# Attention score and output pipeline reworked around one-bank PSUM tiles: chunked stick-breaking scan, deferred value products, new PSUM tag split, and rebalanced filler jobs

A Trainium2 kernel in Tile, reviewed for correctness before it was run.

## The reference

~~~python
import jax, jax.numpy as jnp
from jax import lax
import numpy as np
D_MODEL = 1024
BATCH = 1
SEQ = 1024
DEPTH = 1
CHUNK = 64
Q_BLOCK = 128
POOL_WIDTH = D_MODEL // 2
POOL_WINDOWS = (2, 4, 8, 16)
N_POOL_GROUPS = len(POOL_WINDOWS)
POOL_GROUP = POOL_WIDTH // N_POOL_GROUPS
SB_HEAD_DIM = 64
SB_HEADS = (D_MODEL // 2) // SB_HEAD_DIM
SB_WIDTH = SB_HEADS * SB_HEAD_DIM
IN_WIDTH = POOL_WIDTH + 3 * SB_WIDTH
N_BRANCHES = 2
D_FF = 4 * D_MODEL
RMS_EPS = 1e-6
kernel_name = "hybrid_pool_stickbreak_block"
def rmsnorm(x, gain):
    xf = x.astype(jnp.float32)
    y = xf * lax.rsqrt(jnp.mean(xf * xf, axis=-1, keepdims=True) + RMS_EPS)
    return (y * gain.astype(jnp.float32)).astype(x.dtype)
def multiscale_pool(u, w_pool_mix, pool_scale):
    S = u.shape[1]
    uf = u.astype(jnp.float32)
    cs = jnp.concatenate([jnp.zeros_like(uf[:, :1]), jnp.cumsum(uf, axis=1)], axis=1)
    hi = jnp.arange(S) + 1
    outs = []
    for g, w in enumerate(POOL_WINDOWS):
        c0, c1 = g * POOL_GROUP, (g + 1) * POOL_GROUP
        lo = jnp.maximum(hi - w, 0)
        csg = cs[:, :, c0:c1]
        win_sum = csg[:, hi] - csg[:, lo]
        count = (hi - lo).astype(jnp.float32)[None, :, None]
        pooled = win_sum / count - uf[:, :, c0:c1]
        outs.append(jnp.einsum('bsc,cd->bsd', pooled.astype(u.dtype), w_pool_mix[g]))
    y = jnp.concatenate(outs, axis=-1)
    return y * pool_scale
def stick_breaking_attention(q, k, v):
    S = q.shape[2]
    scale = SB_HEAD_DIM ** -0.5
    outs = []
    for blk in range(S // Q_BLOCK):
        t0, t1 = blk * Q_BLOCK, (blk + 1) * Q_BLOCK
        qb, kb, vb = q[:, :, t0:t1], k[:, :, :t1], v[:, :, :t1]
        z = jnp.einsum('bhqd,bhkd->bhqk', qb, kb).astype(jnp.float32) * scale
        mask = jnp.arange(t1)[None, :] < jnp.arange(t0, t1)[:, None]
        log_1mb = jnp.where(mask, jax.nn.log_sigmoid(-z), 0.0)
        tail = lax.cumsum(log_1mb, axis=3, reverse=True) - log_1mb
        attn = jnp.where(mask, jnp.exp(jax.nn.log_sigmoid(z) + tail), 0.0)
        outs.append(jnp.einsum('bhqk,bhkd->bhqd', attn.astype(vb.dtype), vb))
    return jnp.concatenate(outs, axis=2)
def setup_inputs(seed: int = 0) -> dict:
    key = jax.random.key(seed)
    ks = jax.random.split(key, 20)
    f32 = jnp.float32
    nrm = lambda k, shape, fan_in: jax.random.normal(k, shape, f32) * (fan_in ** -0.5)
    gain = lambda k, n: 1.0 + 0.02 * jax.random.normal(k, (n,), f32)
    return {
        "x": jax.random.normal(ks[0], (BATCH, SEQ, D_MODEL), f32),
        "g_pre_mix": gain(ks[1], D_MODEL),
        "w_in": nrm(ks[2], (D_MODEL, IN_WIDTH), D_MODEL),
        "w_pool_mix": nrm(ks[3], (N_POOL_GROUPS, POOL_GROUP, POOL_GROUP), POOL_GROUP),
        "pool_scale": gain(ks[4], POOL_WIDTH),
        "w_br_pool": nrm(ks[5], (POOL_WIDTH, D_MODEL), POOL_WIDTH),
        "w_br_sb": nrm(ks[6], (SB_WIDTH, D_MODEL), SB_WIDTH),
        "w_gate": nrm(ks[7], (D_MODEL, N_BRANCHES * D_MODEL), D_MODEL),
        "b_gate": 0.01 * jax.random.normal(ks[8], (N_BRANCHES * D_MODEL,), f32),
        "w_out": nrm(ks[9], (D_MODEL, D_MODEL), D_MODEL),
        "g_post_mix": gain(ks[10], D_MODEL),
        "g_pre_mlp": gain(ks[11], D_MODEL),
        "w_up": nrm(ks[12], (D_MODEL, D_FF), D_MODEL),
        "w_down": nrm(ks[13], (D_FF, D_MODEL), D_FF),
        "g_post_mlp": gain(ks[14], D_MODEL),
    }
def reference(x, g_pre_mix, w_in, w_pool_mix, pool_scale, w_br_pool, w_br_sb,
              w_gate, b_gate, w_out, g_post_mix, g_pre_mlp, w_up, w_down, g_post_mlp):
    B, S, _ = x.shape
    for _layer in range(DEPTH):
        h = rmsnorm(x, g_pre_mix)
        proj = jnp.einsum('bsd,de->bse', h, w_in)
        u_pool = proj[..., :POOL_WIDTH]
        qkv = proj[..., POOL_WIDTH:].reshape(B, S, 3, SB_HEADS, SB_HEAD_DIM)
        q, k, v = (jnp.transpose(qkv[:, :, i], (0, 2, 1, 3)) for i in range(3))
        y_pool = jnp.einsum('bsc,cd->bsd', multiscale_pool(u_pool, w_pool_mix, pool_scale), w_br_pool)
        o_sb = stick_breaking_attention(q, k, v)
        o_sb = jnp.transpose(o_sb, (0, 2, 1, 3)).reshape(B, S, SB_WIDTH)
        y_sb = jnp.einsum('bsc,cd->bsd', o_sb, w_br_sb)
        gates = jax.nn.sigmoid(jnp.einsum('bsd,de->bse', h, w_gate) + b_gate)
        merged = gates[..., :D_MODEL] * y_pool + gates[..., D_MODEL:] * y_sb
        mix = jnp.einsum('bsd,de->bse', merged, w_out)
        x = x + rmsnorm(mix, g_post_mix)
        h2 = rmsnorm(x, g_pre_mlp)
        a = jnp.square(jax.nn.relu(jnp.einsum('bsd,df->bsf', h2, w_up)))
        ff = jnp.einsum('bsf,fd->bsd', a, w_down)
        x = x + rmsnorm(ff, g_post_mlp)
    return x
_drawn_inputs = setup_inputs
def setup_inputs(seed=0):
    import zlib
    import numpy as np
    out = dict(_drawn_inputs(seed))
    spreads = {}
    factors = {'g_pre_mix': 3.071,
     'pool_scale': 13.29,
     'b_gate': 23.428,
     'g_post_mix': 10.557,
     'g_pre_mlp': 37.414,
     'g_post_mlp': 60.537}
    for name, (base, spread) in spreads.items():
        noise = np.random.default_rng([zlib.crc32(name.encode()), seed]).standard_normal(out[name].shape)
        drawn = base * np.exp(spread * noise) if base else spread * noise
        out[name] = __import__('jax').numpy.asarray(drawn.astype(out[name].dtype))
    for name, factor in factors.items():
        out[name] = (out[name] * factor).astype(out[name].dtype)
    return out
~~~

## The kernel before

This version passed the check below.

Parts that the change does not touch are left out, as marked.

~~~python
import contextlib
import itertools
import concourse.bass as bass
import concourse.tile as tile
from concourse import mybir
F32 = mybir.dt.float32
F32R = mybir.dt.float32r
BF16 = mybir.dt.bfloat16
AF = mybir.ActivationFunctionType
ALU = mybir.AluOpType
PSUM = bass.MemoryType.PSUM
DRAM = bass.MemoryType.DRAM
VS = 33
LAG = 4
P = 128
H = 512
NK = 8
EPS = 1e-6
TABLES = "natural_log_exp_and_others"
N_U, N_QK, N_V, N_G, N_BR, N_OUT, N_UP, N_DN = 4, 8, 4, 16, 8, 8, 32, 32
O_U = 0
O_QK = O_U + N_U
O_V = O_QK + N_QK
O_G = O_V + N_V
O_BR = O_G + N_G
O_OUT = O_BR + N_BR
O_UP = O_OUT + N_OUT
O_DN = O_UP + N_UP
N_W = O_DN + N_DN
V_PRE_MIX, V_POST_MIX, V_PRE_MLP, V_POST_MLP, V_PSC, V_BG, N_VEC = 0, 8, 16, 24, 32, 36, 52
class Block:
    def __init__(self, tc, x, w, wmix, vec, eye, eyeb, maskb, rcnt, out):
# ... lines 33 to 38 left out
        self.side, self.side_at, self.steps = None, None, 0
        self.pin = False
        self.cut = 1024
        self.marks = []
    def prep(self, key, g, pieces=(), load=None, stash=None):
        nc = self.nc
        raw = self.wp.tile([P, 1024], F32, name="wraw", tag="wraw", bufs=2)
        if stash is None:
            hi = self.wp.tile([P, 1024], F32R, name="whi", tag="whi", bufs=3)
            lo = self.wp.tile([P, 1024], F32R, name="wlo", tag="wlo", bufs=3)
        else:
            t = self.hp.tile([P, 2, 1024], F32R, name="stash", tag=stash)
            hi, lo = t[:, 0, :], t[:, 1, :]
        edges = [0] + list(pieces) + [1024]
        for a, b in zip(edges, edges[1:]):
            c = slice(a, b)
            nc.sync.dma_start(raw[:, c], self.w[g][:, c])
            if load is not None:
                load()
            n = min(b - a, self.cut)
            for i in range(a, b, n):
                c = slice(i, i + n)
                nc.scalar.copy(hi[:, c], raw[:, c])
                self.last_lo = nc.vector.tensor_sub(lo[:, c], raw[:, c], hi[:, c].bitcast(F32)).ins
        self.prepped[key] = (hi, lo)
    def weights(self, key, ahead=1):
        i = self.order_at[key]
        while self.next_prep <= min(i + ahead, len(self.order) - 1):
            self.prep(*self.order[self.next_prep])
            self.next_prep += 1
# ... lines 69 to 72 left out
    def set_order(self, order):
        self.order = order
        self.order_at = {o[0]: i for i, o in enumerate(order)}
        assert len(self.order_at) == len(order)
    def mm3(self, ps, terms, first=True, last=True):
        nc = self.nc
        n = len(terms)
        for i, (wh, wl, rh, rl) in enumerate(terms):
            if self.pin and len(self.marks) >= LAG:
                with self.tc.issue_after(self.marks[-LAG].ins):
                    nc.tensor.matmul(ps, wh, rh, start=first and i == 0, stop=False)
            else:
                nc.tensor.matmul(ps, wh, rh, start=first and i == 0, stop=False)
            nc.tensor.matmul(ps, wh, rl, start=False, stop=False)
            nc.tensor.matmul(ps, wl, rh, start=False, stop=last and i == n - 1)
    def dense_steps(self, ps, wt, rhs, c0=0, cn=H):
        wh, wl = wt
        rh, rl = rhs
        for k in range(NK):
            a, b, c = slice(k * P, k * P + P), slice(c0, c0 + cn), (k == 0, k == NK - 1)
            self.mm3(ps, [(wh[:, a], wl[:, a], rh[:, k, b], rl[:, k, b])], *c)
            self.tick()
# ... lines 95 to 101 left out
    def tick(self):
        self.steps += 1
        while self.side_at is not None and self.steps >= self.side_at:
            self.side_at = next(self.side, None)
    def finish_side(self):
        while self.side_at is not None:
            self.side_at = next(self.side, None)
    def rstd(self, ms, pool, tmp, n=H, bufs=2, out=None, b=None):
        nc = self.nc
        y = out if out is not None else pool.tile([P, H], F32, name="ny", tag="ny", bufs=bufs)[:, :n]
        b = b if b is not None else pool.tile([P, H], F32, name="nb", tag=tmp[0], bufs=tmp[1])[:, :n]
        if self.table_inst is not None:
            with self.tc.issue_after(self.table_inst):
                nc.scalar.activation(y, ms, AF.Ln, bias=self.eps)
        else:
            nc.scalar.activation(y, ms, AF.Ln, bias=self.eps)
        nc.scalar.activation(y, y, AF.Exp, scale=-0.5)
        nc.vector.scalar_tensor_tensor(out=b, in0=ms, scalar=EPS, in1=y, op0=ALU.add, op1=ALU.mult)
        nc.vector.tensor_mul(b, b, y)
        nc.vector.scalar_tensor_tensor(out=y, in0=b, scalar=-3.0, in1=y, op0=ALU.add, op1=ALU.mult)
        return y
    def split_gain(self, src, gain, r, hi, lo, pool):
        nc = self.nc
        n = src.shape[-1]
        f = pool.tile([P, H], F32, name="nf", tag="nf", bufs=4)[:, :n]
        nc.vector.scalar_tensor_tensor(out=f, in0=src, scalar=gain, in1=r, op0=ALU.mult, op1=ALU.mult)
        nc.scalar.copy(hi, f)
        nc.vector.tensor_sub(lo, f, hi.bitcast(F32))
    def build(self):
# ... lines 131 to 134 left out
        self.fill = {
            -1: [("g", 0)],
            0: [("g", 8), ("g", 1)],
            1: [("q", 1), ("k", 1), ("g", 9)],
            2: [("g", 2), ("g", 10), ("v", 0, 12)],
            3: [("q", 2), ("k", 2), ("v", 12, 32)],
            4: [("g", 3), ("g", 11)],
            5: [("q", 3), ("k", 3), ("g", 4)],
            6: [("g", 12), ("g", 5), ("g", 13)],
            7: [("g", 6), ("g", 14), ("g", 7)],
            8: [("g", 15)],
        }
        order += [(("v", 0, j), O_V + j) for j in range(2)]
        for h in range(-1, 9):
            for f in self.fill[h]:
                if f[0] == "v":
                    if f[1] == 0:
                        order += [(("v", 1, j), O_V + 2 + j) for j in range(2)]
                elif f[0] == "g":
                    if f[-1] != 1 or len(f) == 2:
                        order.append((f[:2], O_G + f[1]))
                else:
                    order.append((f, O_QK + 2 * f[1] + (f[0] == "k")))
        order += [(("br", e), O_BR + e) for e in range(8)]
        kept = {3: "t2_hi", 4: "t2_lo"}
# ... lines 160 to 163 left out
        cp = tc.alloc_tile_pool(name="const", bufs=1, side="left")
        self.wp = tc.alloc_tile_pool(name="weights", bufs=1, side="left")
        self.big = tc.alloc_tile_pool(name="big", bufs=1, side="left")
        dp = tc.alloc_tile_pool(name="scratch", bufs=1, space=DRAM)
        self.gscr = [dp.tile([P, 1024], F32, name=f"gscr{i}") for i in range(16)]
        self.yscr = [[dp.tile([P, 1024], F32R, name=f"yscr{i}_{j}") for j in range(2)] for i in range(4)]
        self.pscr = [[dp.tile([P, 4, H], F32, name=f"pscr{i}_{j}") for i in range(4)] for j in range(2)]
        self.ascr = [[dp.tile([P, 4, H], F32, name=f"ascr{f}_{h}") for h in range(2)] for f in range(8)]
        self.tscr = [dp.tile([P, 4, H], F32, name=f"tscr{f}") for f in range(4)]
        self.wscr = [[dp.tile([P, 4, 512], F32, name=f"wscr{n}_{q}") for q in range(4)] for n in range(4)]
        self.wsums = self.weight_sums()
        self.xscr = [[dp.tile([P, H], F32, name=f"xscr{h}_{e}") for e in range(8)] for h in range(2)]
        self.vt = cp.tile([P, N_VEC], F32, name="vt")
        nc.scalar.preload_act_table_set(TABLES)
        self.ones = cp.tile([P, P], F32, name="ones")
        nc.vector.memset(self.ones, 1.0 / 1024.0)
        self.one1 = cp.tile([P, 1], F32, name="one1")
        nc.vector.memset(self.one1, 1.0)
        self.eps = cp.tile([P, 1], F32, name="eps")
        nc.vector.memset(self.eps, EPS)
        self.gn = cp.tile([P, 32], F32, name="gn")
        self.eye = cp.tile([P, P], F32, name="eye")
        self.past = cp.tile([P, 1024], mybir.dt.uint8, name="past")
        self.rcnt = cp.tile([P, 16], F32, name="rcnt")
        self.rp = tc.alloc_tile_pool(name="row", bufs=1, side="left")
        self.rb = [self.rp.tile([P, H], F32, name=f"rb{h}") for h in range(2)]
        self.rcol = cp.tile([P, NK], F32, name="rcol")
        edge = tc.alloc_tile_pool(name="edge", bufs=1, side="right")
        self.edge = edge.tile([P, 24], F32, name="edge")
        self.dps = tc.alloc_tile_pool(name="att_d", bufs=2, space=PSUM)
        self.zps = tc.alloc_tile_pool(name="att_z", bufs=1, space=PSUM)
# ... lines 195 to 201 left out
    def phase_in(self):
        tc, nc = self.tc, self.nc
        pa = tc.alloc_tile_pool(name="in_a", bufs=1, side="right")
        xs = [pa.tile([P, NK, H], F32, name=f"x{h}") for h in range(2)]
# ... lines 206 to 208 left out
        for g in range(3):
            pool, tag, n = (self.wp, "wraw", 2) if g < 2 else (pa, "uraw", 1)
            us.append((
                pool.tile([P, 1024], F32, name="wraw", tag=tag, bufs=n),
                self.wp.tile([P, 1024], F32R, name="whi", tag="whi", bufs=3),
                self.wp.tile([P, 1024], F32R, name="wlo", tag="wlo", bufs=3),
# ... lines 215 to 219 left out
        for g in range(3):
            load_w(nc.gpsimd, g, 0, 256)
        load(0, 0, 1)
        nc.sync.dma_start(self.vt, self.vec)
        nc.vector.tensor_scalar(out=self.gn, in0=self.vt[:, 0:32], scalar1=-0.5, scalar2=None, op0=ALU.mult)
        load(0, 1, 1)
        load_w(nc.sync, 0, 256, 512)
# ... lines 227 to 243 left out
        past = pa.tile([P, 1024], F32, name="past")
        nc.gpsimd.memset(past, 1.0)
        nc.gpsimd.affine_select(
            out=past, in_=past, pattern=[[1, 1024]], compare_op=ALU.is_ge, fill=0.0, base=P - 1024,
            channel_multiplier=-1,
        )
        nc.gpsimd.tensor_copy(self.past, past)
        zero = pa.tile([P, H], BF16, name="zero")
        nc.vector.memset(zero, 0.0)
        idle = self.zps.tile([P, H], F32, name="idle", tag="o", bufs=1)
        for _ in range(9):
            nc.tensor.matmul(idle, zero[:, :P], zero, start=True, stop=True)
        self.hT = []
        accs = []
        for h in range(2):
            hi = self.big.tile([P, NK, H], F32R, name=f"hT_hi{h}", tag=f"big_hi{h}")
            lo = self.big.tile([P, NK, H], F32R, name=f"hT_lo{h}", tag=f"big_lo{h}")
            self.hT.append((hi, lo))
            acc = pa.tile([P, H], F32, name="acc", bufs=2)
            accs.append(acc)
            for k in range(NK):
                g = self.gn[:, k : k + 1]
                nc.scalar.activation(hi[:, k, :], xs[h][:, k, :], AF.Copy, scale=g)
                nc.vector.scalar_tensor_tensor(
                    out=lo[:, k, :], in0=xs[h][:, k, :], scalar=g, in1=hi[:, k, :].bitcast(F32),
                    op0=ALU.mult, op1=ALU.subtract,
                )
            for k in range(NK):
                sq = pa.tile([P, H], F32, name="sq", bufs=3) if k else acc
                nc.scalar.activation(sq, xs[h][:, k, :], AF.Square)
                if k:
                    nc.vector.tensor_add(acc, acc, sq)
        def stats(h):
            ms = self.zps.tile([P, H], F32, name="ms", tag="at" if h == 0 else "o", bufs=1)
            nc.tensor.matmul(ms, self.ones, accs[h], start=True, stop=True)
            self.rstd(ms, pa, ("sq", 3), out=self.rb[h])
            rt = self.zps.tile([P, H], F32, name="rt", tag="at", bufs=1)
            for j in range(4):
                nc.tensor.transpose(rt[:, j * P : j * P + P], self.rb[h][:, j * P : j * P + P], self.eye)
            nc.vector.tensor_copy(
                self.rcol[:, 4 * h : 4 * h + 4].rearrange("p (j o) -> p j o", o=1),
                rt.rearrange("p (j o) -> p j o", o=P)[:, :, 0:1],
            )
        z0 = self.zps.tile([P, 1024], F32, name="zu0", tag="z", bufs=2)
        z1 = self.zps.tile([P, 1024], F32, name="zu1", tag="z", bufs=2)
        d2 = [self.dps.tile([P, H], F32, name="du", tag="d") for _ in range(2)]
        dst = [d2] + [[z[:, h * H : h * H + H] for h in range(2)] for z in (z0, z1)]
        gens = [self.dense_steps(dst[g][0], self.weights(("u", g), 0), self.hT[0]) for g in range(3)]
        for k in range(NK):
            for g in gens:
# ... lines 294 to 303 left out
        for g in range(3):
            if g == 0:
                self.beside(stats_side())
            self.dense(dst[g][1], self.weights(("u", g), 1), self.hT[1])
        self.finish_side()
        pa.release()
        kw = dict(side="right", reuse_waits="tile")
        self.op = tc.alloc_tile_pool(name="oT", bufs=1, **kw)
        self.qp = tc.alloc_tile_pool(name="qk", bufs=1, **kw)
        self.vp = tc.alloc_tile_pool(name="v", bufs=1, **kw)
        pb = tc.alloc_tile_pool(name="in_b", bufs=1, **kw)
        self.sp = pb
        self.qk, self.v = {}, {}
        def u_out(g, ps):
            if g not in us:
                us[g] = self.op.tile([P, 1024], F32, name=f"u{g}", tag=f"oT{g}")
            for h, d in ps:
                nc.vector.tensor_mul(us[g][:, h * H : h * H + H], d, self.rb[h])
        wm = pb.tile([P, 4, P], F32, name="wm", tag="win", bufs=3)
        nc.sync.dma_start(wm, self.wmix)
        wmh = pb.tile([P, 4, P], F32R, name="wmh")
        wml = pb.tile([P, 4, P], F32R, name="wml")
        nc.scalar.copy(wmh, wm)
        nc.vector.tensor_sub(wml, wm, wmh.bitcast(F32))
        def pool_group(g):
            u = us[g]
            cur = u
            for i in range(g + 1):
                sh = 1 << i
                nxt = pb.tile([P, 1024], F32, name="win", tag="win", bufs=3)
# ... lines 334 to 337 left out
            nc.vector.scalar_tensor_tensor(
                out=cur[:, w:], in0=cur[:, w:], scalar=1.0 / w, in1=u[:, w:], op0=ALU.mult, op1=ALU.subtract
            )
            nc.vector.tensor_mul(cur[:, :w], cur[:, :w], self.rcnt[:, :w])
            nc.vector.tensor_sub(cur[:, :w], cur[:, :w], u[:, :w])
            return cur
        def pool_mix(g, cur):
            sc = self.vt[:, V_PSC + g : V_PSC + g + 1]
            yl = us[g]
            ph = pb.tile([P, 1024], F32R, name="ph")
            pq = pb.tile([P, 1024], F32R, name="pq")
            nc.scalar.copy(ph, cur)
            nc.vector.tensor_sub(pq, cur, ph.bitcast(F32))
            for h in range(2):
                c = slice(h * H, h * H + H)
                d = self.zps.tile([P, H], F32, name="dm", tag=("o", "at")[h], bufs=1)
                self.mm3(d, [(wmh[:, g, :], wml[:, g, :], ph[:, c], pq[:, c])])
                nc.scalar.activation(cur[:, c].bitcast(F32R), d, AF.Copy, scale=sc)
                nc.vector.scalar_tensor_tensor(
                    out=yl[:, c].bitcast(F32R), in0=d, scalar=sc, in1=cur[:, c], op0=ALU.mult, op1=ALU.subtract
                )
            for t, scr in zip((cur, yl), self.yscr[g]):
                nc.gpsimd.dma_start(scr.bitcast(F32), t)
        u_out(0, list(enumerate(dst[0])))
        pooled = [pool_group(0)]
        u_out(1, list(enumerate(dst[1])))
        for h in range(2):
            d = self.dps.tile([P, H], F32, name="du", tag="d")
            self.dense(d, self.weights(("u", 3)), self.hT[h])
            u_out(3, [(h, d)])
            if h == 0:
                pool_mix(0, pooled[0])
                pooled.append(pool_group(1))
                u_out(2, list(enumerate(dst[2])))
        self.run(self.job_qk("q", 0, 0))
        pool_mix(1, pooled[1])
        pooled.append(pool_group(2))
        self.run(self.job_qk("q", 0, 1))
        pool_mix(2, pooled[2])
        pooled.append(pool_group(3))
        self.run(self.job_qk("k", 0, 0))
        pool_mix(3, pooled[3])
# ... lines 380 to 384 left out
    def job_qk(self, kind, p, h):
        nc = self.nc
        d = self.dps.tile([P, H], F32, name="dqk", tag="d")
        if (kind, p) not in self.qk:
            self.qk[(kind, p)] = [
                self.qp.tile([P, 1024], F32R, name=f"{kind}{2 * p + i}", tag=kind, bufs=3) for i in range(2)
# ... lines 391 to 393 left out
        sc = 0.125 if kind == "q" else 1.0
        c = slice(h * H, h * H + H)
        s = self.sp.tile([P, H], F32, name="qs", tag="gs", bufs=2)
        nc.vector.scalar_tensor_tensor(out=s, in0=d, scalar=sc, in1=self.rb[h], op0=ALU.mult, op1=ALU.mult)
        for i in range(2):
            b, o = 64 * i, 64 - 64 * i
            nc.scalar.copy(ts[i][b : b + 64, c], s[b : b + 64, :])
            nc.vector.tensor_sub(ts[i][o : o + 64, c], s[b : b + 64, :], ts[i][b : b + 64, c].bitcast(F32))
        if kind == "q" and h == 1:
            sw = []
            for i in range(2):
                s = self.qp.tile([P, 1024], F32R, name=f"qs{2 * p + i}", tag="qs", bufs=3)
                for a in (0, 64):
                    nc.sync.dma_start(s[a : a + 64, :].bitcast(F32), ts[i][64 - a : 128 - a, :].bitcast(F32))
                sw.append(s)
            self.qk[("qs", p)] = sw
    def job_v(self, grp):
        nc = self.nc
        w = [self.weights(("v", grp, j), 1 - j) for j in range(2)]
        for t in (7, 6, 5, 4, 3, 2, 1, 0):
            d = self.dps.tile([P, H], F32, name="dv", tag="d")
            h, c = t // 4, (t % 4) * P
            rh, rl = self.hT[h]
            for k in range(NK):
                wh, wl = w[k // 4]
                b = slice((k % 4) * 256, (k % 4) * 256 + 256)
                self.mm3(
                    d[:, :256], [(rh[:, k, c : c + P], rl[:, k, c : c + P], wh[:, b], wl[:, b])], k == 0, k == NK - 1
# ... lines 422 to 424 left out
            v = self.vp.tile([P, 4, P], F32R, name=f"v{grp}_{t}", tag="v", bufs=11)
            dd = d[:, :256].rearrange("p (h x) -> p h x", h=4)
            r = self.rcol[:, t : t + 1]
            nc.scalar.activation(v[:, :, 0:64], dd, AF.Copy, scale=r)
            nc.vector.scalar_tensor_tensor(
                out=v[:, :, 64:128], in0=dd, scalar=r, in1=v[:, :, 0:64].bitcast(F32), op0=ALU.mult, op1=ALU.subtract
            )
            self.v[(grp, t)] = v
    def job_gate(self, i, h):
        nc = self.nc
        d = self.dps.tile([P, H], F32, name="dg", tag="d")
        yield from self.dense_steps(d, self.weights(("g", i)), self.hT[h])
        s = self.sp.tile([P, H], F32, name="gs", tag="gs", bufs=2)
        nc.vector.tensor_mul(s, d, self.rb[h])
        self.after = nc.scalar.activation(s, s, AF.Sigmoid, bias=self.vt[:, V_BG + i : V_BG + i + 1])
        out = nc.gpsimd.dma_start(self.gscr[i][:, h * H : h * H + H], s)
        with self.tc.issue_after(out.ins):
            next(self.wsums)
    def fillers(self, h):
        out = []
        for f in self.fill[h]:
            if f[0] == "v":
                if f[1] == 0:
                    self.vg = self.job_v(1)
                out.append([self.vg, f[2] - f[1], f[2] == 32])
            elif f[0] == "g":
                out += [[self.job_gate(f[1], hf), 8, True] for hf in f[2:] or range(2)]
            else:
                out += [[self.job_qk(f[0], f[1], hf), 8, True] for hf in range(2)]
        return out
    def att_scores(self, h, i):
        nc = self.nc
        p, j = h // 2, h % 2
        q, qs, k = self.qk[("q", p)][j], self.qk[("qs", p)][j], self.qk[("k", p)][j]
        w = (i + 1) * P
        z = self.zps.tile([P, 1024], F32, name="z", tag="z", bufs=2)
        pieces = [(0, max(256, min(H, w)))]
        if w > H:
            pieces.append((H, max(256, w - H)))
        tt = slice(i * P, i * P + P)
        for c, n in pieces:
            m = nc.tensor.matmul(z[:, c : c + n], q[:, tt], k[:, c : c + n], start=True, stop=False)
            if c == 0:
                self.marks.append(m)
            nc.tensor.matmul(z[:, c : c + n], qs[:, tt], k[:, c : c + n], start=False, stop=True)
        odd = i // 2 % 2
        tl = self.tp.tile([P, 1024 if odd else 768], F32, name="T", tag=f"T{odd}", bufs=2)
        f = self.tp.tile([P, 1024], F32, name="F", tag="F", bufs=1)
        nc.scalar.activation(tl[:, :w], z[:, :w], AF.Sigmoid)
        nc.scalar.activation(f[:, :w], z[:, :w], AF.Sigmoid, scale=-1.0)
        fr = f[:, w - 1 :: -1]
        nc.gpsimd.affine_select(
            out=tl[:, w - P : w], in_=tl[:, w - P : w], pattern=[[-1, P]], compare_op=ALU.is_gt, fill=0.0, base=0,
            channel_multiplier=1,
        )
        past = self.past[:, 1024 - w :][:, ::-1]
        nc.vector.tensor_tensor_scan(fr, fr, past, 1.0, ALU.mult, ALU.max)
        nc.vector.tensor_mul(tl[:, : w - 1], tl[:, : w - 1], f[:, 1:w])
        return tl
    def att_out(self, h, g, a):
        nc = self.nc
        o = self.zps.tile([P, 256], F32, name="o", tag="o", bufs=1)
        hd = (h % 4) * P
        for m in range(g + 1):
            diag = m == g
            at = self.zps.tile([P, H], F32, name="at", tag="at", bufs=1)
            hi = self.tp.tile([P, H], F32R, name="ahi", tag="ahi", bufs=2)
            lo = self.tp.tile([P, H], F32R, name="alo", tag="alo", bufs=2)
            for b, (s, tt) in enumerate(((2 * m + 1, 0), (2 * m + 1, 1), (2 * m, 0), (2 * m, 1))):
                if diag and b == 0:
                    continue
                t = nc.tensor.transpose(at[:, b * P : b * P + P], a[tt][:, s * P : s * P + P], self.eye)
            self.marks.append(t)
            self.pump(self.w_out)
            c0 = P if diag else 0
            if diag:
                nc.gpsimd.memset(hi[:, 0:P].bitcast(F32), 0.0)
                nc.gpsimd.memset(lo[:, 0:P].bitcast(F32), 0.0)
            nc.scalar.copy(hi[:, c0:], at[:, c0:])
            nc.vector.tensor_sub(lo[:, c0:], at[:, c0:], hi[:, c0:].bitcast(F32))
            for part in (hi, lo):
                for s, c in ((2 * m + 1, 0), (2 * m, 256)):
                    v = self.v[(h // 4, s)].rearrange("p h x -> p (h x)")[:, hd : hd + P]
                    first = m == 0 and c == 0 and part is hi
                    t = nc.tensor.matmul(o, v, part[:, c : c + 256], start=first, stop=diag and c == 256 and part is lo)
            self.marks.append(t)
        b = 64 * (h % 2)
        u = self.sp.tile([P, 256], F32, name="ou", tag="ou", bufs=1)
        nc.scalar.copy(u[64:128, :], o[64:128, :])
        nc.vector.tensor_add(self.oT[h // 2][b : b + 64, g * 256 : g * 256 + 256], o[0:64, :], u[64:128, :])
    def pump(self, share):
        self.credit += share
        while self.credit >= 1.0 and self.queue:
            self.credit -= 1.0
            self.advance()
        if not self.queue:
            self.credit = 0.0
    def advance(self):
# ... lines 523 to 529 left out
    def phase_attention(self):
        tc, nc = self.tc, self.nc
        self.oT = [self.op.tile([P, 1024], F32, name=f"oT{p}", tag=f"oT{p}") for p in range(4)]
        kw = dict(side="right", reuse_waits="tile")
        self.tp = tc.alloc_tile_pool(name="att", bufs=1, **kw)
        self.sp = tc.alloc_tile_pool(name="att_s", bufs=1, **kw)
        self.credit, self.queue = 0.0, []
        self.w_out = 2.3
        self.pin = True
        self.cut = 512
        prev = None
        for h in range(8):
# ... lines 542 to 545 left out
            self.queue = fl
            ws, fr = [11.7, 8.6, 5.5, 2.3], 0.4
            share = ws if h else [0.0, 0.0] + ws[2:]
            w_in = max(0.0, n - (9 if h == 0 else 10) * self.w_out) / sum(share)
            vg = self.job_v(0) if h == 0 else None
            for g in (3, 2, 1, 0):
                a = []
                for j in range(2):
                    a.append(self.att_scores(h, 2 * g + j))
                    self.pump(w_in * share[3 - g] * (1 - fr if j else fr))
                if h == 0 and g > 1:
                    if g == 3:
                        vq = [(vg, 32)] + [(f[0], f[1]) for f in self.fillers(-1)]
                    left = VS if g == 3 else 999
                    while vq and left:
                        left -= 1
                        if next(vq[0][0], self) is self:
                            vq.pop(0)
                if prev is not None:
                    self.att_out(*prev)
                prev = (h, g, a)
# ... lines 567 to 569 left out
        for _ in range(8):
            self.advance()
        self.w_out = 8.0
        self.att_out(*prev)
        while self.queue:
            self.advance()
        self.pin = False
        self.cut = 1024
        self.yy = []
        for i in range(8):
            t = self.qp.tile([P, 1024], F32R, name=f"y{'hl'[i % 2]}{i // 2}", tag=("q", "qs", "k")[i % 3], bufs=3)
            nc.gpsimd.dma_start(t.bitcast(F32), self.yscr[i // 2][i % 2].bitcast(F32))
            self.yy.append(t)
        self.first_pool = [self.dps.tile([P, H], F32, name="dbr", tag="d") for _ in range(2)]
        for h in range(2):
            self.branch_mm(self.first_pool[h], 0, 0, h, (self.yy[0::2], self.yy[1::2]))
        for p in (self.sp, self.tp, self.vp, self.zps):
            p.release()
    def branch_mm(self, d, e, b, h, x):
        wh, wl = self.weights(("br", e))
        c = slice(h * H, h * H + H)
        terms = []
        for k in range(4):
            a = slice((4 * b + k) * P, (4 * b + k + 1) * P)
            terms.append((wh[:, a], wl[:, a], x[0][k][:, c], x[1][k][:, c]))
        self.mm3(d, terms)
    def bank(self):
        self.banks += 1
        pool, n = (self.dps, 2) if self.banks % 7 < 2 else (self.ps, 5)
        return pool.tile([P, H], F32, name="d", tag="d", bufs=n)
    def phase_post(self):
        tc, nc = self.tc, self.nc
        pp = tc.alloc_tile_pool(name="post", bufs=1, side="right", reuse_waits="tile")
        self.ps = tc.alloc_tile_pool(name="ps", bufs=5, space=PSUM, reuse_waits="tile")
        self.banks = 1
        oh, ol = [], []
        for p in range(4):
            oh.append(pp.tile([P, 1024], F32R, name=f"oh{p}"))
            ol.append(pp.tile([P, 1024], F32R, name=f"ol{p}"))
# ... lines 609 to 611 left out
        for h in range(2):
            hi = self.big.tile([P, NK, H], F32R, name=f"mg_hi{h}", tag=f"big_hi{h}")
            lo = self.big.tile([P, NK, H], F32R, name=f"mg_lo{h}", tag=f"big_lo{h}")
            mg.append((hi, lo))
        xs = ((self.yy[0::2], self.yy[1::2]), (oh, ol))
        def products(e, b):
            ds = []
            for h in range(2):
                d = self.bank()
                self.branch_mm(d, e, b, h, xs[b])
                ds.append(d)
            return ds
        def gated(e, b, ds):
            i = 8 * b + e
            gt = pp.tile([P, 1024], F32, name="gate", tag="gate", bufs=3)
            nc.gpsimd.dma_start(gt, self.gscr[i])
            out = []
            for h in range(2):
                t = pp.tile([P, H], F32, name="t", tag=f"t{b}", bufs=2)
                nc.vector.tensor_mul(t, gt[:, h * H : h * H + H], ds[h])
                out.append(t)
            return out
        def merge(e, p, q):
# ... lines 635 to 655 left out
        self.hp = tc.alloc_tile_pool(name="h2", bufs=1, side="right", reuse_waits="tile")
        self.sum0 = tc.alloc_tile_pool(name="sum0", bufs=1, side="right", reuse_waits="tile")
        ch = tc.alloc_tile_pool(name="chain", bufs=1, side="right", reuse_waits="tile")
# ... lines 659 to 661 left out
        for h in range(2):
            mix = [ch.tile([P, 4, H], F32, name=f"mix{h}_{i}") for i in range(2)]
            self.xb.append(mix)
            acc = ch.tile([P, H], F32, name="acc", bufs=1)
            def mix_out(e, d, first):
                nc.scalar.copy(mix[e // 4][:, e % 4, :], d)
                sq = acc if first else ch.tile([P, H], F32, name="sq", tag="nf", bufs=2)
                nc.scalar.activation(sq, d, AF.Square)
                if not first:
                    nc.vector.tensor_add(acc, acc, sq)
            order = range(8) if h == 0 else range(7, -1, -1)
            prev = None
            for e in order:
                d = self.bank()
                wt = self.weights(("out", 0 if e > 2 else h, e))
                for k, _ in enumerate(self.dense_steps(d, wt, mg[h])):
                    if k == 3 and prev is not None:
                        mix_out(*prev, prev[0] == order[0])
                prev = (e, d)
            mix_out(*prev, False)
            self.finish_side()
            self.beside(self.chain(ch, h, mix, acc))
    def operand(self, name, t=None, at=0):
        if t is None:
            t = [self.hp.tile([P, 4, H], F32R, name=f"{name}_{n}") for n in ("hi", "lo")]
        self.op7[name] = tuple(x[:, at : at + 4, :] for x in t)
    def fill_operand(self, name, k, src):
        nc = self.nc
# ... lines 690 to 692 left out
    def chain(self, ch, h, mix, acc):
        nc = self.nc
        xr = []
        for i, n in enumerate(("hi", "lo")):
            t = self.hp.tile([P, 4, H], F32, name=f"xr{h}_{n}", tag=f"t4_{n}")
# ... lines 698 to 700 left out
        tmp = self.hp.tile([P, 4, H], F32, name=f"tmp{h}", tag="t3_hi")
        yield 3
        ms = self.ps.tile([P, H], F32, name="ms", tag="ms", bufs=1)
        nc.tensor.matmul(ms, self.ones, acc, start=True, stop=True)
        r = self.rstd(ms, ch, None, bufs=1, b=tmp[:, 3, :])
        acc2 = ch.tile([P, H], F32, name="acc2", bufs=1)
        for e in range(8):
            yield 6 + 3 * e
            m = mix[e // 4][:, e % 4, :]
            with self.tc.issue_after(self.last_lo) if h else contextlib.nullcontext():
                nc.vector.scalar_tensor_tensor(
                    out=m, in0=m, scalar=self.gn[:, V_POST_MIX + e : V_POST_MIX + e + 1], in1=r,
                    op0=ALU.mult, op1=ALU.mult,
                )
                nc.vector.tensor_add(m, m, xr[e])
# ... lines 716 to 721 left out
        ms = self.ps.tile([P, H], F32, name="ms", tag="ms", bufs=1)
# ... lines 723 to 731 left out
        t = [self.big.tile([P, NK, H], F32R, name=f"b{h}_{n}", tag=f"big_{n}{h}") for n in ("hi", "lo")]
# ... lines 733 to 744 left out
        for c in ("t2", "t3", "t4"):
            self.operand(c, [self.hp.tile([P, 4, H], F32R, name=f"{c}_{n}", tag=f"{c}_{n}") for n in ("hi", "lo")])
        for k in range(4):
# ... lines 748 to 760 left out
            self.fill_operand("t4", k, b21)
    def half(self, ps, wt, at, name):
        wh, wl = wt
        oh, ol = self.op7[name]
# ... lines 765 to 768 left out
    def pair_raw(self, i):
        raw = []
        big = self.big.tile([P, 4, 1024], F32, name="braw", tag="big_lo0") if i % 2 else None
        for j, f in enumerate(self.pair(i)):
            t = big[:, j, :] if i % 2 else self.wp.tile([P, 1024], F32, name="wraw", tag="wraw", bufs=2)
# ... lines 774 to 776 left out
    def split_weights(self, src, pool, tag, bufs):
        nc = self.nc
        n = src.shape[-1]
        hi = pool.tile([P, 1024], F32R, name=f"{tag}hi", tag=f"{tag}hi", bufs=bufs)[:, :n]
        lo = pool.tile([P, 1024], F32R, name=f"{tag}lo", tag=f"{tag}lo", bufs=bufs)[:, :n]
# ... lines 782 to 798 left out
    def pair_weights(self, i):
        raw = self.pair_raw(i)
        sums = [self.sum0.tile([P, 1024], F32, name="sums", tag="sums", bufs=2) for _ in range(2)]
# ... lines 802 to 806 left out
    def phase_mlp(self):
# ... lines 808 to 812 left out
        for n, (i, j) in enumerate([(0, 0), (1, 0), (0, 1), (1, 1)] + [(i, j) for i in range(2, 16) for j in range(2)]):
# ... lines 814 to 816 left out
            t = self.ch.tile([P, H], F32, name="p1", tag="p1", bufs=3)
            nc.scalar.copy(t, d)
            nc.sync.dma_start(self.pscr[j][i // 4][:, i % 4, :], t)
            if n == 29:
                raw = self.pair_raw(0)
                sums = [self.sum0.tile([P, 1024], F32, name="sums", tag="sums", bufs=2) for _ in range(2)]
# ... lines 823 to 827 left out
        self.mp = mp = tc.alloc_tile_pool(name="up", bufs=1, side="right", reuse_waits="tile")
        def buf(name):
            return mp.tile([P, H], F32, name=name, tag="a", bufs=14)
# ... lines 831 to 838 left out
        for i in range(16):
# ... lines 840 to 842 left out
            f1, f2 = self.pair(i)
            def product(wt, at, name):
                d = self.bank()
                self.half(d, wt, at, name)
# ... lines 847 to 888 left out
    def down(self):
        tc, nc = self.tc, self.nc
        mp = tc.alloc_tile_pool(name="mlp", bufs=1, side="right", reuse_waits="tile")
        slots = []
        for n in ("hi0", "lo0", "hi1", "lo1"):
            t = self.big.tile([P, 2, 2048], F32, name=f"slots_{n}", tag=f"big_{n}")
            slots.append((t[:, 0, :].rearrange("p (e n) -> p e n", e=4), t[:, 1, :].rearrange("p (k n) -> p k n", k=4)))
        ff = [[mp.tile([P, H], F32, name=f"ff{i}_{e}") for e in range(8)] for i in range(2)]
        accs = [mp.tile([P, H], F32, name=f"acc{h}") for h in range(2)]
        for tag, n in (("r", 4), ("xr", 3)):
            mp.tile([P, H], F32, name=tag, tag=tag, bufs=n)
# ... lines 900 to 906 left out
        def ext_b(src, u):
            pool, tag = ((self.wp, "wraw"), (mp, "ext_b"))[next(turn) % 2]
            t = pool.tile([P, 1024], F32, name="ext_b", tag=tag, bufs=2).rearrange("p (k n) -> p k n", k=2)
            load_in(t, src[u // 2][:, 2 * (u % 2) : 2 * (u % 2) + 2, :])
            return t
        def split(w, b, last):
# ... lines 913 to 915 left out
            for src, pool, tag, bufs, shape in ((w, *wpool, "p (e n) -> p e n"), (b, *bpool, "p (k n) -> p k n")):
                n = src.shape[1]
                hi, lo = (
                    pool.tile([P, 1024], F32R, name=f"{tag}{c}", tag=f"{tag}{c}", bufs=bufs).rearrange(shape, **{shape[3]: n})
# ... lines 920 to 934 left out
        def slot(u):
            return slots[u // 2][1][:, 2 * (u % 2) : 2 * (u % 2) + 2, :]
        def first(u):
            load_in(slot(u), b11[u // 2][:, 2 * (u % 2) : 2 * (u % 2) + 2, :])
            return slot(u)
# ... lines 940 to 969 left out
        def total(h, e):
            first = sums[h] == 0
            sums[h] += 1
            sq = accs[h] if first else mp.tile([P, H], F32, name="sq", tag="r", bufs=4)
# ... lines 974 to 998 left out
        def residual(h, e):
            t = mp.tile([P, H], F32, name="xr", tag="xr", bufs=3)
            nc.gpsimd.dma_start(t, self.xscr[h][e])
            return t
        def norm(h, x1, gap, c=slice(0, H), behind=(None,)):
            at = gap
            yield at
            ms = self.ps.tile([P, H], F32, name="ms", tag="ms", bufs=1)[:, c]
# ... lines 1007 to 1026 left out
        def last_tokens(c, ops, side):
            n = c.stop - c.start
            for e in range(4):
# ... lines 1030 to 1038 left out
                sq = mp.tile([P, H], F32, name="sq", tag="r", bufs=4)[:, :n]
# ... lines 1040 to 1108 left out
def kernel(**inputs):
# ... lines 1110 to 1113 left out
    args = {
        n: nc.dram_tensor(n, t.shape, mybir.dt.from_np(t.dtype), kind="ExternalInput").ap() for n, t in arrays.items()
    }
    args["out"] = nc.dram_tensor("out", (2, 8, P, H), F32, kind="ExternalOutput").ap()
# ... lines 1118 to 1122 left out
~~~

## The change

The change lets the tensor engine run ahead of the softmax-like stage by using PSUM in one-bank pieces: three `z` banks and two `at` banks instead of two double-bank `z` tiles and one `at`. Scores are computed and scanned in 512-column chunks from the newest keys to the oldest, and the running product is carried from chunk to chunk through the scan's initial value. The value products of one transposed block are issued only after the transposes of the next block, so the tensor engine does not wait for the hi/lo split. Gates 4 and 12 are split over two heads to even out the filler work, and the input phase is adapted to the new PSUM tags.

~~~diff
--- before.py
+++ after.py
@@ -137,11 +137,11 @@
             0: [("g", 8), ("g", 1)],
             1: [("q", 1), ("k", 1), ("g", 9)],
             2: [("g", 2), ("g", 10), ("v", 0, 12)],
             3: [("q", 2), ("k", 2), ("v", 12, 32)],
-            4: [("g", 3), ("g", 11)],
-            5: [("q", 3), ("k", 3), ("g", 4)],
-            6: [("g", 12), ("g", 5), ("g", 13)],
+            4: [("g", 3), ("g", 11), ("g", 4, 0)],
+            5: [("g", 4, 1), ("q", 3), ("k", 3), ("g", 12, 0)],
+            6: [("g", 12, 1), ("g", 5), ("g", 13)],
             7: [("g", 6), ("g", 14), ("g", 7)],
             8: [("g", 15)],
         }
         order += [(("v", 0, j), O_V + j) for j in range(2)]
@@ -273,22 +273,22 @@
                 nc.scalar.activation(sq, xs[h][:, k, :], AF.Square)
                 if k:
                     nc.vector.tensor_add(acc, acc, sq)
         def stats(h):
-            ms = self.zps.tile([P, H], F32, name="ms", tag="at" if h == 0 else "o", bufs=1)
+            ms = self.zps.tile([P, H], F32, name="ms", tag="o", bufs=1)
             nc.tensor.matmul(ms, self.ones, accs[h], start=True, stop=True)
             self.rstd(ms, pa, ("sq", 3), out=self.rb[h])
-            rt = self.zps.tile([P, H], F32, name="rt", tag="at", bufs=1)
+            rt = self.zps.tile([P, H], F32, name="rt", tag="o", bufs=1)
             for j in range(4):
                 nc.tensor.transpose(rt[:, j * P : j * P + P], self.rb[h][:, j * P : j * P + P], self.eye)
             nc.vector.tensor_copy(
                 self.rcol[:, 4 * h : 4 * h + 4].rearrange("p (j o) -> p j o", o=1),
                 rt.rearrange("p (j o) -> p j o", o=P)[:, :, 0:1],
             )
-        z0 = self.zps.tile([P, 1024], F32, name="zu0", tag="z", bufs=2)
-        z1 = self.zps.tile([P, 1024], F32, name="zu1", tag="z", bufs=2)
         d2 = [self.dps.tile([P, H], F32, name="du", tag="d") for _ in range(2)]
-        dst = [d2] + [[z[:, h * H : h * H + H] for h in range(2)] for z in (z0, z1)]
+        zu = [self.zps.tile([P, H], F32, name="zu", tag="z", bufs=3) for _ in range(3)]
+        zu.append(self.zps.tile([P, H], F32, name="zu", tag="at", bufs=2))
+        dst = [d2, zu[:2], zu[2:]]
         gens = [self.dense_steps(dst[g][0], self.weights(("u", g), 0), self.hT[0]) for g in range(3)]
         for k in range(NK):
             for g in gens:
                 next(g)
@@ -349,9 +349,9 @@
             nc.scalar.copy(ph, cur)
             nc.vector.tensor_sub(pq, cur, ph.bitcast(F32))
             for h in range(2):
                 c = slice(h * H, h * H + H)
-                d = self.zps.tile([P, H], F32, name="dm", tag=("o", "at")[h], bufs=1)
+                d = self.zps.tile([P, H], F32, name="dm", tag=("o", "at")[h], bufs=h + 1)
                 self.mm3(d, [(wmh[:, g, :], wml[:, g, :], ph[:, c], pq[:, c])])
                 nc.scalar.activation(cur[:, c].bitcast(F32R), d, AF.Copy, scale=sc)
                 nc.vector.scalar_tensor_tensor(
                     out=yl[:, c].bitcast(F32R), in0=d, scalar=sc, in1=cur[:, c], op0=ALU.mult, op1=ALU.subtract
@@ -456,39 +456,43 @@
         nc = self.nc
         p, j = h // 2, h % 2
         q, qs, k = self.qk[("q", p)][j], self.qk[("qs", p)][j], self.qk[("k", p)][j]
         w = (i + 1) * P
-        z = self.zps.tile([P, 1024], F32, name="z", tag="z", bufs=2)
-        pieces = [(0, max(256, min(H, w)))]
-        if w > H:
-            pieces.append((H, max(256, w - H)))
-        tt = slice(i * P, i * P + P)
-        for c, n in pieces:
-            m = nc.tensor.matmul(z[:, c : c + n], q[:, tt], k[:, c : c + n], start=True, stop=False)
-            if c == 0:
-                self.marks.append(m)
-            nc.tensor.matmul(z[:, c : c + n], qs[:, tt], k[:, c : c + n], start=False, stop=True)
         odd = i // 2 % 2
         tl = self.tp.tile([P, 1024 if odd else 768], F32, name="T", tag=f"T{odd}", bufs=2)
         f = self.tp.tile([P, 1024], F32, name="F", tag="F", bufs=1)
-        nc.scalar.activation(tl[:, :w], z[:, :w], AF.Sigmoid)
-        nc.scalar.activation(f[:, :w], z[:, :w], AF.Sigmoid, scale=-1.0)
-        fr = f[:, w - 1 :: -1]
-        nc.gpsimd.affine_select(
-            out=tl[:, w - P : w], in_=tl[:, w - P : w], pattern=[[-1, P]], compare_op=ALU.is_gt, fill=0.0, base=0,
-            channel_multiplier=1,
-        )
-        past = self.past[:, 1024 - w :][:, ::-1]
-        nc.vector.tensor_tensor_scan(fr, fr, past, 1.0, ALU.mult, ALU.max)
-        nc.vector.tensor_mul(tl[:, : w - 1], tl[:, : w - 1], f[:, 1:w])
+        tt = slice(i * P, i * P + P)
+        past = self.past[:, 1024 - w :]
+        for c in range((w - 1) // H * H, -1, -H):
+            n = min(H, w - c)
+            top = c + n == w
+            cols = slice(c, c + max(256, n))
+            z = self.zps.tile([P, H], F32, name="z", tag="z", bufs=3)
+            zz = z[:, : max(256, n)]
+            m = nc.tensor.matmul(zz, q[:, tt], k[:, cols], start=True, stop=False)
+            if top:
+                self.marks.append(m)
+            nc.tensor.matmul(zz, qs[:, tt], k[:, cols], start=False, stop=True)
+            nc.scalar.activation(f[:, c : c + n], z[:, :n], AF.Sigmoid, scale=-1.0)
+            nc.scalar.activation(tl[:, c : c + n], z[:, :n], AF.Sigmoid)
+            if top:
+                nc.gpsimd.affine_select(
+                    out=tl[:, w - P : w], in_=tl[:, w - P : w], pattern=[[-1, P]], compare_op=ALU.is_gt, fill=0.0,
+                    base=0, channel_multiplier=1,
+                )
+            fr = f[:, c : c + n][:, ::-1]
+            nc.vector.tensor_tensor_scan(
+                fr, fr, past[:, c : c + n][:, ::-1], 1.0 if top else f[:, c + n : c + n + 1], ALU.mult, ALU.max
+            )
+            e = c + n - top
+            nc.vector.tensor_mul(tl[:, c:e], tl[:, c:e], f[:, c + 1 : e + 1])
         return tl
     def att_out(self, h, g, a):
         nc = self.nc
         o = self.zps.tile([P, 256], F32, name="o", tag="o", bufs=1)
-        hd = (h % 4) * P
         for m in range(g + 1):
             diag = m == g
-            at = self.zps.tile([P, H], F32, name="at", tag="at", bufs=1)
+            at = self.zps.tile([P, H], F32, name="at", tag="at", bufs=2)
             hi = self.tp.tile([P, H], F32R, name="ahi", tag="ahi", bufs=2)
             lo = self.tp.tile([P, H], F32R, name="alo", tag="alo", bufs=2)
             for b, (s, tt) in enumerate(((2 * m + 1, 0), (2 * m + 1, 1), (2 * m, 0), (2 * m, 1))):
                 if diag and b == 0:
@@ -501,14 +505,26 @@
                 nc.gpsimd.memset(hi[:, 0:P].bitcast(F32), 0.0)
                 nc.gpsimd.memset(lo[:, 0:P].bitcast(F32), 0.0)
             nc.scalar.copy(hi[:, c0:], at[:, c0:])
             nc.vector.tensor_sub(lo[:, c0:], at[:, c0:], hi[:, c0:].bitcast(F32))
-            for part in (hi, lo):
-                for s, c in ((2 * m + 1, 0), (2 * m, 256)):
-                    v = self.v[(h // 4, s)].rearrange("p h x -> p (h x)")[:, hd : hd + P]
-                    first = m == 0 and c == 0 and part is hi
-                    t = nc.tensor.matmul(o, v, part[:, c : c + 256], start=first, stop=diag and c == 256 and part is lo)
-            self.marks.append(t)
+            self.att_products()
+            self.pending = (h, g, m, o, hi, lo)
+    def att_products(self):
+        nc = self.nc
+        if self.pending is None:
+            return
+        h, g, m, o, hi, lo = self.pending
+        self.pending = None
+        diag = m == g
+        hd = (h % 4) * P
+        for part in (hi, lo):
+            for s, c in ((2 * m + 1, 0), (2 * m, 256)):
+                v = self.v[(h // 4, s)].rearrange("p h x -> p (h x)")[:, hd : hd + P]
+                first = m == 0 and c == 0 and part is hi
+                t = nc.tensor.matmul(o, v, part[:, c : c + 256], start=first, stop=diag and c == 256 and part is lo)
+        self.marks.append(t)
+        if not diag:
+            return
         b = 64 * (h % 2)
         u = self.sp.tile([P, 256], F32, name="ou", tag="ou", bufs=1)
         nc.scalar.copy(u[64:128, :], o[64:128, :])
         nc.vector.tensor_add(self.oT[h // 2][b : b + 64, g * 256 : g * 256 + 256], o[0:64, :], u[64:128, :])
@@ -534,8 +550,9 @@
         self.tp = tc.alloc_tile_pool(name="att", bufs=1, **kw)
         self.sp = tc.alloc_tile_pool(name="att_s", bufs=1, **kw)
         self.credit, self.queue = 0.0, []
         self.w_out = 2.3
+        self.pending = None
         self.pin = True
         self.cut = 512
         prev = None
         for h in range(8):
@@ -570,8 +587,10 @@
         for _ in range(8):
             self.advance()
         self.w_out = 8.0
         self.att_out(*prev)
+        self.pump(self.w_out)
+        self.att_products()
         while self.queue:
             self.advance()
         self.pin = False
         self.cut = 1024
~~~

## The check

The check is the build for the chip, then a run in the instruction-level simulator with its race detector on. The run must end, and the outputs must be finite and agree with the reference within bounds. The ways it can end:

A. it passes
B. a data race: two accesses to the same memory (SBUF, PSUM or DRAM) that nothing orders, a PSUM bank conflict among them
C. a semaphore race: a wait that different increments can meet, or an increment or clear that is not ordered with a wait and can change what the wait sees
D. deadlock or hang: instructions wait on each other for ever, whether the build finds the cycle, the simulator stops, or the run times out
E. NaN or inf turns up in an output or on the way
F. wrong values: finite, but they differ from the reference by more than the check allows
G. a read of memory that was never written or still holds another tile's data, or an access out of bounds
H. the build refuses the kernel: no space, an operand or instruction that the hardware rules do not allow, or a check of the builder such as low-precision accumulation
I. the chip stops the program with an error

## The review, before the run

**PSUM budget.** Before: `d` 2, `z` 2×2, `o` 1 and `at` 1, which is 8 banks. After: `d` 2, `z` 3, `at` 2 and `o` 1, again 8. `bufs` agrees for every tag shown: `bufs=h + 1` gives `o` 1 and `at` 2. `zps` still totals 6 banks, which `ps` (5 plus `ms`) later takes over.

**Input phase.** `zu[0..2]` fill the three `z` slots and `zu[3]` takes one `at` slot until `u_out(2, ...)`. `pool_mix(0)` is traced before that and uses the second `at` slot. In `stats`, `ms` and `rt` now share `o`. `rt` needs `rb`, which needs `ms`, so the two are serial anyway. Safe.

**Chunked scan.**
- For w=640 the loop gives c=512 (n=128, `top`) and then c=0 (n=512). For w≤512 there is one chunk.
- `past[:, c : c + n]` matches the columns of `f`.
- The carry `f[:, c + n : c + n + 1]` is column 512 after the upper scan, which is exactly the state a single scan would hold.
- A pointer scalar on this instruction is legal: the Trainium skill's VectorE page mentions one for `tensor_tensor_scan`.
- The read follows a write on the same engine, and Tile tracks it.
- For the product, `e = c + n - top`. The top chunk covers c..w-2 with `f` c+1..w-1. The lower covers 0..511 with `f` 1..512, and column 512 is already scanned.
- Column w-1 of `tl` is zeroed by `affine_select`. The diagonal block always lies in the top chunk, because n≥128.
- The matmul reads at least 256 columns of `k`, the same range as before, and only `z[:, :n]` is used.

**Deferred products.**
- `hi` and `lo` of block m live until block m+1 has its own copies, so two are alive against `bufs=2`. The next pair needs the slot of block m-1, whose products were already traced.
- `o` has one slot. The new `o` is first written in `att_products`, after the previous group's diagonal products and evacuation. Slots are given at first write, so the early `tile()` call is harmless.
- `start=first` occurs once per `o` tile, and no other group opens in that bank in between.
- The last pending block is flushed after `self.att_out(*prev)`, before `oT` is used.
- `self.pending` is initialised, and it carries its own h, g and m.

**Value tiles, the least trusted place.** The tag `v` has 11 slots: eight of group 0 and three of group 1. In head 3, tiles `v1_4` to `v1_0` need five slots freed by group 0.
- Each release is now one block later. `v0_7` and `v0_6` are freed in `att_out(3,2)` m=0, `v0_5` and `v0_4` in `att_out(3,1)` m=0, and `v0_3` and `v0_2` only in head 4's `att_out(3,0)`.
- So the write of `v1_0` is traced before the products that free its slot, and it holds one `d` bank meanwhile.
- Those products need only their own `hi`/`lo`, `o` and old `v` tiles, none of which waits for `v1_0`. The second `d` slot keeps the gate filler moving.
- A `dv` matmul may wait for a `d` slot behind `v1_2`, but the releasing products do not depend on it.
- `issue_after(self.marks[-LAG].ins)` only queues `mm3` matmuls behind earlier marks, and the releasing products carry no such edge and need no new value tile, so here it closes no cycle.
- The old version already needed such overtaking. By pump arithmetic (about 45.03 of 52 steps) `v1_2` was written just before the m=2 products that free its slot.
- Group 1 is first read in `att_out(4,3)`, later than all of this.

**Fillers and weights.**
- All 16 gates appear once in `order`: a half with trailing 0 appends the key, and a half with trailing 1 and length 3 is skipped.
- `f[2:] or range(2)` yields the right halves, so there are still 32 calls of `next(self.wsums)`.
- The consumption order g4, g4, q3, k3, g12, g12, g5 matches `order`. In this stretch at most three weights are live against `bufs=3`.
- q3 and k3 finish within head 5, before head 6 reads them.

**Numerics.** The scan carries the same fp32 state, and the accumulation order into `o` is unchanged.

Chances: A 0.88, B 0.01, C 0.01, D 0.04, E 0.005, F 0.02, G 0.015, H 0.015, I 0.005.

Forecast: A.

## The result

The version passed the check. It also gave the right result on a Trainium2 chip.

## Which parts matter

Each of these was run through the same check:

- the change without its part at lines 277 to 290 (from `ms = self.zps.tile([P, H], F32, name="ms", tag="at" if h == 0 else "o"`) of the kernel before: was refused by the build ("AssertionError: In a pool, same tags must have the same bufs, align_bytes and offset, but bufs 2 != 1 or align_bytes 32 != 32 or offset None != None for at /   line 1138, in kernel: Block(tc, **args).build() /   line 195, in build: self.phase_in()")
- the change without its part at lines 353 to 469 (from `d = self.zps.tile([P, H], F32, name="dm", tag=("o", "at")[h], bufs=1)`) of the kernel before: was refused by the build ("AssertionError: In a pool, same tags must have the same bufs, align_bytes and offset, but bufs 1 != 2 or align_bytes 32 != 32 or offset None != None for at /   line 1148, in kernel: Block(tc, **args).build() /   line 195, in build: self.phase_in()")
- the change without its part at lines 487 to 510 (from `hd = (h % 4) * P`) of the kernel before: was refused by the build ("AssertionError: In a pool, same tags must have the same bufs, align_bytes and offset, but bufs 1 != 2 or align_bytes 32 != 32 or offset None != None for at /   line 1127, in kernel: Block(tc, **args).build() /   line 196, in build: self.phase_attention()")

## Why

The run shows that the whole change holds. The part-out runs settle one point only: tag agreement. The rest is read from the code.

**One tag, one slot count.** Each of the three runs with a part left out was refused with "In a pool, same tags must have the same bufs", for `at`. `at` is requested in `phase_in` (`zu.append(... tag="at", bufs=2)`), in `pool_mix` (`bufs=h + 1`, which gives `o` 1 and `at` 2) and in `att_out` (`bufs=2`). One site left at 1 stops the build. These refusals say nothing of the scan, the deferral or the timing.

**PSUM space.** The tags now take `d` 2, `z` 3, `at` 2 and `o` 1, which is all 8 banks. With the two double-bank `z` tiles kept beside a second `at`, the sum would be 9 (not run).

**Chunked scan.** The loop `range((w - 1) // H * H, -1, -H)` goes from the newest keys down. The lower chunk starts from `f[:, c + n : c + n + 1]`, which the upper scan has already replaced by its running product. Both scans run on VectorE and no explicit wait in the kernel orders them. Tile sees the write and the read of that column and adds the wait. An ascending loop would read that column before this tile had written it (not run). `1.0` in both chunks would drop the newer keys from the lower chunk's products: finite wrong values (not run).

**Chunk edge.** With `e = c + n - top`, the lower chunk multiplies column 511 by column 512 of `f`, and the top chunk stops before column w-1. That last column is zeroed by the `affine_select` in the `top` branch. Subtracting 1 in both chunks would leave column 511 without its tail product (not run).

**Deferred products.** Block m writes its `hi` and `lo`, then `self.att_products()` issues block m-1, then `self.pending` takes block m. At most two pairs are live against `bufs=2`. `self.pending` carries its own `o`. The diagonal call evacuates that `o` before a later call gives the next `o` its first write, so one slot is enough. The flush after `self.att_out(*prev)` issues head 7, group 0. Without it, part of `oT[3]` would never be written (not run).

**Input phase.** `ms` and `rt` share the one `o` slot. `rt` transposes `rb[h]`, which `rstd` makes from `ms`, so the slot passes on in data order.

**Value tiles.** Eight group-0 and three group-1 tiles fill the 11 slots, and head 3 then writes five more.
- By the pump arithmetic, the write of `v1_4` (the waiter) is traced before `att_out(3,2)` m=0, whose call issues the products (the holder) that release `v0_7` and `v0_6`.
- Those products need only their own `hi`/`lo`, `o` and old `v` tiles, and none of these depends on `v1_4`. Other ready work may overtake the waiter, so no cycle forms.
- The build, which finds slot deadlocks, accepted the kernel.

**Fillers.** `f[-1] != 1 or len(f) == 2` adds the weights of gates 4 and 12 once each, at the half ending in 0. `f[2:] or range(2)` runs each half once. A whole-gate entry in two heads would fail `assert len(self.order_at) == len(order)` (not run).

**Not settled.** No run isolates the filler split, the stats move, the deferral or the flush. The part-out runs stop at the tag check. Lines left out hold `n`, `advance` and the yields of `job_v`, so the exact trip at which a value tile waits is an estimate. Nothing shown measures speed.

## On a chip

A simulator pass alone would leave open real engine timing. The Trainium skill's VectorE page reports that a [P, 1] operand is read stale on the chip when no semaphore orders it after the previous Vector op. The scan's carry is a [P, 1] operand too. In code order the upper chunk's `tensor_mul` stands between the two scans, and the page found that one intervening Vector op also removes the stale read, but ready work may be reordered, so the carry rests on Tile's wait. Here the result states that the version also gave the right result on a Trainium2 chip, though nothing shown says over how many runs.

## The review in hindsight

The forecast was right. Two steps decided it. One worked w=640 through and found the carry at column 512 to be "exactly the state a single scan would hold". The other counted two live `hi`/`lo` pairs against `bufs=2`. The review also checked `bufs` at every shown site of each tag, which is the one point the part-out runs confirm.

The value-tile count has a real gap. It says "the write of `v1_0` is traced before the products that free its slot" and names no other new tile as traced before its release in the new version.

By the same pump arithmetic, with 52 steps in head 3, about 12.07 + 2.30 + 8.88 + 9.20 + 5.68 = 38.13 steps are pumped before `att_out(3,2)`. The 32 steps of `q` and `k` come first, so `v1_4` is written at step 36 or 37. The review's own list frees `v0_7` and `v0_6` only in `att_out(3,2)` m=0, so `v1_4` waits on later-traced products too. It lets a `dv` matmul wait behind `v1_2`, but it states that `v1_2` is written before its release for the old version alone, though the same holds in the new one.

The argument it gives, that the releasing products depend on no new value tile, covers these cases as well, so the conclusion stands.

## What to carry to other kernels

When a tag's slot count changes, look up every request for that tag in the pool across all phases: the build refuses the kernel if one disagrees. When work is deferred by one step, recount the live tiles of each tag, list every tile now written before its slot's release is traced, and check that the releasing work depends on none of them. When a scan is cut into chunks, check the direction, the carried column and the product at the chunk edge. A [P, 1] carry written by the previous Vector op needs a wait, because the VectorE page measured stale reads without one.
